# A change to a kernel

A Trainium2 kernel in raw Bass. Each change is traced through the code before it is run; then its result is given, and at the end why.

## The inputs

From the reference program:

~~~python
D_MODEL = 2048
BATCH = 1
SEQ = 256
DEPTH = 2
DEC_BATCH = 8
DEC_SEQ = 1
PAST_LEN = 2048
PAGE_SIZE = 128
RW_HD = 64
RW_W = D_MODEL // 4
RW_HEADS = RW_W // RW_HD
RW_LORA_W = 64
RW_LORA_A = 64
RW_LORA_V = 32
RW_LORA_G = 128
RW_P = 3 * RW_W + RW_LORA_W + RW_LORA_A + RW_LORA_G
RW_GN_EPS = 64e-5
RET_V = 128
RET_QK = 64
RET_W = 3 * D_MODEL // 8
RET_HEADS = RET_W // RET_V
RET_P = 2 * RET_HEADS * RET_QK + 2 * RET_W
ML_V = 128
ML_QK = 64
ML_W = D_MODEL - RW_W - RET_W
ML_HEADS = ML_W // ML_V
ML_P = 2 * ML_HEADS * ML_QK + 2 * ML_W + 2 * ML_HEADS
ML_GATE_CAP = 15.0
MIX_W = RW_W + RET_W + ML_W
P_TOTAL = RW_P + RET_P + ML_P
D_FF = ((8 * D_MODEL + 3 * 256 - 1) // (3 * 256)) * 256
CHUNK = 128
ROPE_BASE = 10000.0
LN_EPS = 1e-5
NORM_EPS = 1e-6
ALPHA = (2 * DEPTH) ** 0.25
BETA = (8 * DEPTH) ** -0.25
kernel_name = 'hymba_rwkv7_retnet_mlstm_step'
~~~

The reference program's inputs, by name, type and shape:

~~~text
x_prompt: float32 [1, 256, 2048]
x_sample: float32 [8, 1, 2048]
state_rw_shift: float32 [2, 8, 2048]
state_rw_wkv: float32 [2, 8, 8, 64, 64]
state_ret: float32 [2, 8, 6, 64, 128]
state_ml_c: float32 [2, 8, 6, 64, 128]
state_ml_n: float32 [2, 8, 6, 64]
state_ml_m: float32 [2, 8, 6]
ln0_g: float32 [2048]
ln0_b: float32 [2048]
w_in: float32 [2, 2048, 6412]
rw_mu: float32 [2, 1792]
rw_w0: float32 [2, 512]
rw_w2: float32 [2, 64, 512]
rw_a0: float32 [2, 512]
rw_a2: float32 [2, 64, 512]
rw_g2: float32 [2, 128, 512]
rw_kk: float32 [2, 512]
rw_ka: float32 [2, 512]
rw_rk: float32 [2, 512]
rw_lnx_g: float32 [2, 512]
rw_lnx_b: float32 [2, 512]
rw_v0: float32 [1, 512]
rw_v1: float32 [1, 2048, 32]
rw_vmu: float32 [1, 32]
rw_v2: float32 [1, 32, 512]
ml_ib: float32 [2, 6]
ml_fb: float32 [2, 6]
ml_norm: float32 [2, 768]
w_out: float32 [2, 2048, 2048]
ln1_g: float32 [2, 2048]
ln1_b: float32 [2, 2048]
w_gate: float32 [2, 2048, 5632]
w_up: float32 [2, 2048, 5632]
w_down: float32 [2, 5632, 2048]
ln2_g: float32 [2, 2048]
ln2_b: float32 [2, 2048]
~~~

## The kernel

This version passes the check below. Parts that the changes do not touch are left out, as marked.

~~~python
import numpy as np
import concourse.bass as bass
from concourse import mybir
F32 = mybir.dt.float32
F32R = mybir.dt.float32r
ALU = mybir.AluOpType
ACT = mybir.ActivationFunctionType
AX = mybir.AxisListType
D = 2048
SEQ, NS = 256, 8
T = SEQ + NS
TW = T + NS
TX = TW + 2
XW = -(-TX // 16) * 16
DEPTH = 2
KB = D // 128
# ... lines 17 to 31 left out
GC = 512
RING = 4
# ... lines 34 to 41 left out
TAIL = 12
# ... lines 43 to 51 left out
def constants():
    f = np.float32
    p, q = np.arange(128)[:, None], np.arange(128)[None, :]
    ident = (p == q)
# ... lines 56 to 63 left out
    masks = np.concatenate([strict, incl, neg] + [diagonal(m) for m in [first] + levels], 1).astype(f)
# ... lines 65 to 79 left out
    sel = np.zeros((32 + RW_HEADS, AH + 4, 128), f)
# ... lines 81 to 86 left out
    sums = np.concatenate([np.zeros((128, AH - 1)), np.ones((128, 1)), np.zeros((128, 127 + RW_HEADS - 2)),
                           head[:, None] == np.arange(2)[None], np.zeros((128, 126))], 1).astype(f)
    same = np.zeros((128, NS), f)
# ... lines 90 to 92 left out
    return {'c_mod8': mod8, 'c_base': base, 'c_ident2': ident2, 'c_masks': masks, 'c_rot': rot, 'c_ret': ret, 'c_gam': gam,
            'c_sel': sel.reshape(32 + RW_HEADS, -1), 'c_sums': sums}
def build(nc, a, o):
    mm, tr = nc.tensor.matmul, nc.tensor.transpose
    ds = bass.ds
    here = [-(-nc.sbuf_base // 32) * 32]
    def put(name, shape, dt=F32):
        n = int(np.prod(shape[1:])) * 4
        t = nc.alloc_sbuf_tensor_at(name, shape, dt, offset=here[0])
        here[0] += -(-n // 32) * 32
        return t
    x_at = here[0]
    xh = put("x_hi", [128, KB, XW], F32R)
    xl = put("x_lo", [128, KB, XW], F32R)
    raw = put("w_raw", [128, RING, 2, GC])
    wh = put("w_hi", [128, RING, 2, GC], F32R)
    wl = put("w_lo", [128, RING, 2, GC], F32R)
# ... lines 110 to 114 left out
    masks = put("masks", [128, 3 * 128 + 7 * 64])
    strict_incl, incl, neg = masks[:, 0:256], masks[:, 128:256], masks[:, 256:384]
    dmask = lambda i: masks[:, 384 + 64 * i:448 + 64 * i]
# ... lines 118 to 126 left out
    ident, halves, ones = (base[:, i, :] for i in range(3))
    arena = -(-here[0] // 64) * 64
    def at(name, off, shape, dt=F32):
        assert arena + off + int(np.prod(shape[1:])) * 4 <= nc.sbuf_usable_end, name
        return nc.alloc_sbuf_tensor_at(name, shape, dt, offset=arena + off)
    BLK, BLW = T * 4, TW * 4
# ... lines 133 to 154 left out
    F_R = 2 * FB * HW * 4
    F_SG = F_R + KB * BLK
    F_GU = F_SG + 4 * BLK
# ... lines 158 to 161 left out
    sg = at("sig_gate", F_SG, [128, 4, T])
# ... lines 163 to 171 left out
    P_LN = small[0]
    assert F_END + 1024 <= P_LN
    ln_s = little("ln_sum", [128, T])
    ln_m = little("ln_stat", [128, T])
    parts = at("row_parts", P_LN + T * 4, [128, T], F32R)
    prm_rows = [at("params_rows_first", F_SG, [PRM_ROWS, 128]), at("params_rows_next", F_R, [PRM_ROWS, 128])]
    prm0_tok = at("params0_rows", F_SG + 512, [32, 128])
# ... lines 179 to 211 left out
    shift_toks = [at("shift_rows_first", P_RET, [NS, D]), at("shift_rows_next", F_R + 512, [NS, D])]
    shift_out = at("shift_out", O_H + 2 * BLK, [1 + NS, D])
# ... lines 214 to 252 left out
    over_x = lambda name, off, shape: nc.alloc_sbuf_tensor_at(name, shape, F32, offset=x_at + off)
    X_L = KB * XW * 4
    gains = over_x("y_gains", 0, [128, 2, D])
    gains_s = at("y_gains_sample", F_END, [128, 2, 128])
    Y = over_x("y_tokens", X_L, [128, 2, D])
    ysm = over_x("y_sample_rows", X_L + 8 * D, [128, 128])
    ysq_s = over_x("y_sample_squares", X_L + 8 * D + 512, [128, 128])
    gcol = over_x("y_gain_columns", 8 * D, [128, 2, 128])
    mod8 = at("same_sample", P_LN, [128, 128])
    rsm = at("y_sample_columns", P_LN + 512, [128, 128])
    ycol = at("y_columns", P_LN + T * 4, [128, 46, 2])
# ... lines 264 to 272 stand in the diff
    xsq = at("x_sample_squares", 8 * D + 512, [128, 128])
    xcol = at("x_columns", 8 * D + 1024, [128, 64])
    st6 = xcol[:, 0:48].rearrange("p (t k) -> p t k", t=2)
    mv = xcol[:, 48:52].rearrange("p (t k) -> p t k", t=2)
    sd = xcol[:, 52:54]
    xm1, xnm, xm2, xsd = (xcol[:, 54 + i:55 + i] for i in range(4))
    sel_raw = at("selectors_loaded", P_RW, [128, AH + 4, 128])
    ps = nc.alloc_psum_tensor("psum", [128, 8, 512], F32)
# ... lines 281 to 286 left out
    S = Names()
# ... lines 288 to 316 left out
    def over(ap, n):
        return ap.unsqueeze(2).to_broadcast([ap.shape[0], ap.shape[1], n])
    def each(ap, m):
        return ap.unsqueeze(1).to_broadcast([ap.shape[0], m, ap.shape[1]])
# ... lines 321 to 326 left out
    def each2(ap, m):
        return ap.unsqueeze(1).unsqueeze(1).to_broadcast([ap.shape[0], m, 2, ap.shape[1]])
# ... lines 329 to 348 left out
        before = l * sum(width(p) - 1 for p in range(OPEN, IN_GROUPS + 4)) + sum(width(p) - 1 for p in range(OPEN, pos))
# ... lines 350 to 383 left out
    class Parts:
# ... lines 385 to 397 left out
        def to(self, name):
# ... lines 399 to 401 left out
            following = self.names.index(name) + 1
# ... lines 403 to 405 left out
    with block:
        @block.sync
        def _(sp):
# ... lines 409 to 412 left out
            def load(s, j, src, k0, c0):
                free(s)
                sp.dma_start(raw[:, j % RING, :, :], src[:, k0:k0 + 2, ds(c0, GC)]).then_inc(raw_loaded[j % RING], 16)
# ... lines 416 to 418 left out
            for l in range(DEPTH):
# ... lines 420 to 427 left out
                for i in range(8 * IN_GROUPS):
                    s, group, k = slab0(l, 'in') + i, IN_ORDER[i // 8], 2 * (i % 8)
                    if group == TAIL:
                        free(s)
                        rj, c0 = raw[:, s % RING], TAIL * GC
                        sp.dma_start(rj[:, :, 0:262], win[:, k:k + 2, c0:c0 + 262]).then_inc(raw_loaded[s % RING], 16)
                        sp.dma_start(rj[:, :, 288:294], win[:, k:k + 2, c0 + 262:c0 + 268]).then_inc(tail_loaded[s % RING], 16)
                        if l:
                            sp.dma_start(rj[:, :, 320:352], v1[:, k:k + 2, :]).then_inc(tail_loaded[s % RING], 16)
                    else:
                        load(s, s, win, k, GC * group)
# ... lines 439 to 482 left out
                for part in ((2, 3, 4, 0, 1), (5, 6, 7)):
                    for g in range(4):
                        for j in part:
                            load(s, s, wo, 2 * j, g * GC)
# ... lines 487 to 519 left out
                with sp.Fori(1, FF_GROUPS) as it:
                    for j in range(16):
                        load(it * 16 + (slab0(l, 'up') + j), j, wg if j < 8 else wu, 2 * (j % 8), it * GC)
                wd = a['w_down'][l].rearrange("(k p) n -> p k n", p=128)
                if l + 1 < DEPTH:
                    with sp.Fori(0, 2) as it:
                        for j in range(2 * DOWN_SLABS):
                            load(it * (2 * DOWN_SLABS) + (slab0(l, 'down') + j), j, wd, 2 * (j % DOWN_SLABS),
                                 it * (2 * GC) + GC * (j // DOWN_SLABS))
                else:
                    for j in range(4 * DOWN_SLABS):
                        load(slab0(l, 'down') + j, j, wd, 2 * (j % DOWN_SLABS), GC * (j // DOWN_SLABS))
                        if j == 28:
                            sp.wait_ge(S.x_taken, 3)
                            sp.dma_start(mod8[:, :], a['c_mod8']).then_inc(S.start_loaded, 16)
# ... lines 535 to 541 stand in the diff
                    sp.dma_start(o['y_sample'][:, 0, :].rearrange("s (b c) -> b s c", c=128), ysm[:, :]).then_inc(S.y_stored, 16)
                t, c = i // 4, GC * (i % 4)
                sp.wait_ge(S.ln_folded, 2 * DEPTH + i + (2 if i == 7 else 1))
                sp.dma_start(o['y_prompt'][0, 128 * t:128 * t + 128, c:c + GC], Y[:, t, c:c + GC]).then_inc(S.y_stored, 16)
            sp.wait_ge(S.y_stored, 16 * 9)
            sp.wait_ge(S.shift_stored, 32 * DEPTH)
            sp.wait_ge(S.rw_stored, 16 * 4 * DEPTH)
            sp.wait_ge(S.state_stored, 16 * 5 * DEPTH)
            sp.wait_ge(S.ml_stored, 16 * 10 * DEPTH)
        @block.tensor
        def _(pe):
# ... lines 553 to 634 left out
            def to_rows(src, n, w, bank0, sem):
                for b in range(n):
                    last = tr(ps[0:w, bank0 + b // 4, 128 * (b % 4):128 * (b % 4) + 128], src(b), ident)
                last.then_inc(sem, 1)
            def turn_layer(l, bank, c0):
                pe.wait_ge(S.prm_loaded, 16 * (13 * (l + 1) + l))
                pr = PRM_ROWS if l else PRM_ROWS - 4
                tr(ps[:, bank, c0:c0 + pr], prm_rows[l][0:pr, :], ident[0:pr, 0:pr])
                pe.wait_ge(S.shift_loaded, 16 * (l + 1))
                for b in range(KB):
                    last = tr(ps[:, bank + 1, c0 + 8 * b:c0 + 8 * b + 8], shift_toks[l][:, 128 * b:128 * b + 128],
                              ident[0:NS, 0:NS])
# ... lines 647 to 660 left out
            def turn_rows(blk, bank0, n):
                for b in range(n):
                    bank = ps[:, bank0 + b // 2, 256 * (b % 2):256 * (b % 2) + 256]
                    for t in range(2):
                        last = tr(bank[:, 128 * t:128 * t + 128], x_tok[:, t, 128 * (blk + b):128 * (blk + b) + 128], ident)
# ... lines 666 to 668 left out
            tr(ps[:, 0, 0:32], prm0_tok[:, :], ident[0:32, 0:32]).then_inc(S.prm0_turned, 1)
# ... lines 670 to 677 left out
            tr(ps[:, 1, 128:256], xs[:, :], ident).then_inc(S.x_turned, 1)
# ... lines 679 to 681 left out
            def attention(l, ml, n, bg):
# ... lines 683 to 686 left out
                for c in range(NCH):
# ... lines 688 to 692 left out
                    else:
                        pe.wait_ge(S.a_prepared, n + 1)
                        pe.wait_ge(S.bank_free, freed(l, IN_GROUPS - 1 if ml else IN_ORDER.index(6)))
                    for p in range(AP_):
                        tr(ps[:, 4, 128 * p:128 * p + 128], kw[:, p, CH * c:CH * c + CH], ident)
                    for h in range(AH):
                        last = tr(ps[:, 5 + h // 4, 128 * (h % 4):128 * (h % 4) + 128],
                                  vT(h)[:, CH * c:CH * c + CH], ident)
# ... lines 701 to 793 left out
            for l in range(DEPTH):
# ... lines 795 to 1001 left out
                for c in range(NCH):
                    tr(ps[:, 7, 8 * c:8 * c + AH], row(0)[:, CH * c:CH * c + CH], ident[0:AH, 0:AH])
# ... lines 1004 to 1017 left out
                tr(ps[0:AP_ * NS + AP_, 7, 0:128], mnf[:, :], ident).then_inc(S.state_turned, 1)
# ... lines 1019 to 1046 left out
            def turn(blk, bank0, n=4):
                for b in range(n):
                    for t in range(2):
                        last = tr(ps[:, bank0 + t, 128 * b:128 * b + 128], R[:, blk + b, 128 * t:128 * t + 128], ident)
                return last
            for j in range(YB):
# ... lines 1053 to 1055 left out
                if j in (30, 50, 74):
                    pe.wait_ge(S.evacuated, g0 + g)
                    last = turn(4 * (g - 1), 4 * ((g - 1) % 2))
                    if g == 3:
                        for i, name in enumerate(('ln2_g', 'ln2_b')):
                            last = tr(ps[:, 2, 128 * i:128 * i + 128], gcol[:, i, :], ident)
                    last.then_inc(S.y_turned, 1)
                if j in (2 * DOWN_SLABS, 3 * DOWN_SLABS):
                    pe.wait_ge(S.y_rows, g - 1)
                product(s + j, j, g0 + g, 2 * (j % DOWN_SLABS), FB - 1, hh, hl, T, setat=4 * (g % 2))
            pe.wait_ge(S.y_rows, 3)
            for n in range(4):
# ... lines 1068 to 1076 left out
                        mm(out, w0, hl[:, k, 0:T], start=False, stop=False)
                        last = mm(out, w0, hh[:, k, 0:T], start=False, stop=(k == FB - 1))
                last.then_inc(S.slab_used, 1)
                if n:
                    pe.wait_ge(S.ln_scaled, 10 * DEPTH + n)
                    if n == 3:
                        pe.wait_ge(S.y_rows, 4)
                    turn(11 + n, 2 * ((n - 1) % 2), 1).then_inc(S.y_turned, 1)
# ... lines 1085 to 1099 stand in the diff
            shifted(1)
            pe.wait_ge(S.ln_scaled, 10 * DEPTH + 5)
            tr(ps[:, 0, 128:256], rsm[:, :], ident).then_inc(S.y_turned, 1)
            shifted(2)
            shifted(3)
            for i, x in enumerate((sm1, sm2)):
                pe.wait_ge(S.ln_sum, 2 * DEPTH + 2 + i)
                mm(ps[:, 1, 128 + i:129 + i], mod8[:, :], x, start=True, stop=True).then_inc(S.ln_sum_all, 1)
# ... lines 1108 to 1110 left out
        def _(act):
            own = Own(act, S.act_steps)
            A = nc.scalar.activation
            def hi4(s0):
                for j in range(RING):
# ... lines 1116 to 1118 left out
                    A(wh[:, j, :, :], raw[:, j, :, :], ACT.Copy).then_inc(S.hi_ready, 1)
# ... lines 1120 to 1122 left out
            def hi1(s, turn=None):
# ... lines 1124 to 1127 left out
                A(wh[:, s % RING, :, :], raw[:, s % RING, :, :], ACT.Copy).then_inc(S.hi_ready, 1)
            def hi_in(l, i):
                turn = i // 4 - 2 * IN_ORDER.index(TAIL) if i < 8 * IN_GROUPS and IN_ORDER[i // 8] == TAIL else None
# ... lines 1131 to 1133 left out
            def behind(l, pos, plan_):
                def one(i):
                    at_, group = pos + i // 8, IN_ORDER[pos + i // 8]
                    for n in range(width(at_) if i % 8 == 7 else 0):
# ... lines 1138 to 1141 left out
                        if group < 3:
                            A(px[:, 4 * group + n, :], ps[:, n, 0:TW], ACT.Copy).then_inc(S.bank_free, 1)
                        elif group < 8:
                            A(pret[:, 4 * group - 14 + n, :], ps[:, n, 0:T], ACT.Copy).then_inc(S.bank_free, 1)
                        elif group == TAIL:
                            A(ptail[:, n, :], ps[:, n, 0:TW], ACT.Copy).then_inc(S.bank_free, 1)
                        else:
                            if group == 8 and n == 0:
                                act.wait_ge(S.a_done, 3 * l + 1)
                            A(pml[:, 4 * (group - 8) + n, :], ps[:, n, 0:T], ACT.Copy).then_inc(S.bank_free, 1)
# ... lines 1152 to 1154 left out
            act.dma_start(x_tok[:, 0:2, 0:D // 2], xp[:, :, 0:D // 2]).then_inc(S.x_loaded, 16)
            act.dma_start(x_tok[:, 0:2, D // 2:D], xp[:, :, D // 2:D]).then_inc(S.start_loaded, 16)
# ... lines 1157 to 1164 left out
            def early(n, s, gam_, bet_, ffn=None):
                def squares(q):
                    act.wait_ge(S.ln_centered, 4 * n + q + 1)
                    A(SQ[:, 4 * q:4 * q + 4, :], quarter(n, q), ACT.Square).then_inc(S.ln_squared, 1)
                def normal(i):
# ... lines 1170 to 1176 left out
                    A(xh[:, b0:b1, 0:T], Rp, ACT.Copy).then_inc(S.x_hi_ready, 1)
# ... lines 1178 to 1187 left out
                A(ln_m[:, :], ps[:, 5, 0:T], ACT.Sqrt, bias=eps[:, 0:1], scale=1.0 / D).then_inc(S.ln_std, 1)
# ... lines 1189 to 1207 left out
            def attention(l, ml, n, bg):
                for c in range(NCH):
                    bg.to(f'turn{c}')
                    act.wait_ge(S.a_turned, 2 * n + c + 1)
                    A(ktok[:, c, :], ps[:, 4, 0:384], ACT.Copy)
                    A(vtok[:, c, 0:512], ps[:, 5, :], ACT.Copy)
                    A(vtok[:, c, 512:768], ps[:, 6, 0:256], ACT.Copy).then_inc(S.a_tok, 1)
# ... lines 1215 to 1229 left out
                A(kst[:, :, :].rearrange("p a k -> p (a k)"), ps[:, 4, 0:128 * AP_], ACT.Copy).then_inc(S.a_kv_ready, 1)
# ... lines 1231 to 1258 left out
                if not ml:
                    act.wait_ge(S.bank_free, freed(l, IN_ORDER.index(7)))
                    A(rtmp[:, :, :], pret[:, 12:18, 0:T], ACT.Sigmoid).then_inc(S.a_gate, 1)
                if ml:
                    act.wait_ge(S.a_normed, n + 1)
                    A(oh[:, 10:14, :], ay[:, 0:4, :], ACT.Copy).then_inc(S.a_out_hi, 1)
                    bg.step()
                    act.wait_ge(S.a_out, n + 1)
                    A(oh[:, 14:16, :], ay[:, 4:6, :], ACT.Copy).then_inc(S.a_out_hi, 1)
                    bg.to('spread1')
                else:
# ... lines 1270 to 1272 left out
                    A(oh[:, 4:10, :], ay[:, :, :], ACT.Copy).then_inc(S.a_out_hi, 1)
# ... lines 1274 to 1279 left out
            act.dma_start(masks[:, :], a['c_masks']).then_inc(S.tables_loaded, 16)
# ... lines 1281 to 1284 left out
            def first_high(j):
                act.wait_ge(raw_loaded[j], 16)
                A(wh[:, j, :, :], raw[:, j, :, :], ACT.Copy).then_inc(S.hi_ready, 1)
# ... lines 1288 to 1294 left out
            def high_in(i):
                b0, b1 = PIECES[i]
                A(xh[:, b0:b1, 0:T], piece(0, i), ACT.Copy).then_inc(S.x_hi_ready, 1)
# ... lines 1298 to 1301 left out
            A(xsd, ps[:, 1, 1:2], ACT.Sqrt, bias=eps[:, 0:1], scale=1.0 / D).then_inc(S.ln_squared, 1)
            act.wait_ge(S.ln_centered, 1)
# ... lines 1304 to 1323 left out
            for l in range(DEPTH):
# ... lines 1325 to 1333 left out
                A(shift_out[:, :].rearrange("p (a b) -> p a b", a=4), ps[0:1 + NS, 4:8, :], ACT.Copy).then_inc(S.state_rows, 1)
# ... lines 1335 to 1349 left out
                A(gate[:, :, :], ps[:, 4:8, 0:T], ACT.Copy).then_inc(S.rw_g_taken, 1)
# ... lines 1351 to 1375 left out
                for c in range(NCH):
# ... lines 1377 to 1379 left out
                    A(tok[:, :, :], ps[:, 4:7, :], ACT.Copy).then_inc(S.rw_tok, 1)
                    for name in ('pairs', 'more', 'l'):
                        bg.to(f'{name}{c}')
                    if n == 0:
                        act.wait_ge(S.rw_v_mixed, 1)
                        A(vfirst[:, :, :], px[:, 8:12, 0:T], ACT.Copy).then_inc(S.rw_v_first, 1)
                    act.wait_ge(S.rw_l, n + 1)
                    for g, r in enumerate((upper, lower)):
                        last = A(pairs(lm[r, :, :]), halves_of(4, CH, RW_HEADS)[r, :, :, 64 * g:64 * g + 64], ACT.Copy)
                    last.then_inc(S.rw_l_kept, 1)
                    A(pairs(lmx[lower, :, :]), halves_of(4, CH, RW_HEADS)[lower, :, :, 0:64], ACT.Copy).then_inc(S.rw_l_kept, 1)
                    for lev in range(6):
                        bg.to(f'x{c}.{lev}')
                        for q in range(2):
# ... lines 1394 to 1397 left out
                            last = A(xm[r, hs, 0:w], ps[r, 4 + q, 0:4 * w].rearrange("p (h i) -> p h i", i=w), ACT.Copy)
                            if lev:
                                last = A(tm[r, hs, :], ps[r, 6 + q, 0:256].rearrange("p (h i) -> p h i", i=64), ACT.Copy)
# ... lines 1401 to 1404 left out
                    A(pairs(wsb[:, :].rearrange("p (h v) -> p h v", v=64)), halves_of(6, 64, RW_HEADS), ACT.Copy).then_inc(S.rw_w_kept, 1)
                    bg.to(f'u{c}')
                    act.wait_ge(S.rw_u, n + 1)
                    A(usb[:, :], ps[:, 4, :], ACT.Copy, scale=-1.0).then_inc(S.rw_u_kept, 1)
# ... lines 1409 to 1430 left out
                A(oh[:, 0:4, :], yt[:, :, :], ACT.Copy).then_inc(S.rw_out_hi, 1)
                def out_one(i):
                    q = i // 5
                    for n in range(4 if i % 5 == 4 else 0):
# ... lines 1435 to 1438 left out
                        A(R1[q][:, n, :], ps[:, n, 0:T], ACT.Copy).then_inc(S.bank_free, 1)
# ... lines 1440 to 1452 left out
                A(nrow[:, :], ps[0:AP_ * NS + AP_, 7, 0:128], ACT.Copy).then_inc(S.state_rows, 1)
# ... lines 1454 to 1474 left out
                else:
                    s = slab0(l, 'down')
                    for g, (j, m) in enumerate(((4, 28), (32, 20), (52, 24), (76, 12))):
# ... lines 1478 to 1482 left out
                        for t in range(2):
                            last = A(Y[:, t, GC * g:GC * g + GC], ps[:, 4 * (g % 2) + t, :], ACT.Copy)
                        if g == 2:
                            last = A(gains_s[:, :, :].rearrange("p a f -> p (a f)"), ps[:, 2, 0:256], ACT.Copy)
                        last.then_inc(S.y_rows, 1)
                    own(A(yroot, eps[:, 0:2], ACT.Sqrt))
            def last_rows(n):
                c = 3 * GC + 128 * n
                for t in range(2):
                    last = A(Y[:, t, c:c + 128], ps[:, 2 * (n % 2) + t, 0:128], ACT.Copy)
                last.then_inc(S.y_rows, 1)
            for n in range(3):
                act.wait_ge(S.y_turned, 4 + n)
                last_rows(n)
            act.wait_ge(S.ln_sum, 2 * DEPTH + 1)
# ... lines 1498 to 1504 stand in the diff
            own(A(nms, ps[:, 1, 128:129], ACT.Copy, scale=-1.0 / D))
            A(ysq_s[:, :], ysm[:, :], ACT.Square, bias=nms).then_inc(S.ln_squared, 1)
            act.wait_ge(S.ln_sum_all, 2 * DEPTH + 2)
            A(sds, ps[:, 1, 129:130], ACT.Sqrt, bias=eps[:, 0:1], scale=1.0 / D).then_inc(S.ln_std, 1)
        @block.vector
        def _(dve):
            v = nc.vector
            own = Own(dve, S.dve_steps)
            TT, TS, STT = v.tensor_tensor, v.tensor_scalar, v.scalar_tensor_tensor
# ... lines 1514 to 1520 left out
            def lo4(s0, slots=range(RING)):
                for j in slots:
                    dve.wait_ge(S.hi_ready, s0 + (j + 1))
                    TT(wl[:, j, :, :], raw[:, j, :, :], wh[:, j, :, :].bitcast(F32), ALU.subtract).then_inc(S.lo_ready, 1)
            def lo1(s):
                dve.wait_ge(S.hi_ready, s + 1)
                TT(wl[:, s % RING, :, :], raw[:, s % RING, :, :], wh[:, s % RING, :, :].bitcast(F32),
                   ALU.subtract).then_inc(S.lo_ready, 1)
            def out_part(l, i):
                s0, g0 = slab0(l, 'out'), group0(l, 'out')
                if i > 5 and i % 5 == 1 and i < OUT_A + 2:
                    q = (i - 6) // 5
                    dve.wait_ge(S.bank_free, freed(l, OUT_POS + q))
                    for x in (xh, xl):
                        own(STT(R1[q][:, :, :], x[:, 4 * q:4 * q + 4, 0:T].bitcast(F32), ALPHA, R1[q][:, :, :], ALU.mult, ALU.add))
# ... lines 1536 to 1548 left out
            def columns(src, at_):
                src = src.rearrange("p (c k) -> p k c", c=2)
                own(v.tensor_copy(xh[:, :, at_:at_ + 2], src))
                own(TT(xl[:, :, at_:at_ + 2], src, xh[:, :, at_:at_ + 2].bitcast(F32), ALU.subtract))
            def plain_low(n, q, gam_):
                dve.wait_ge(S.x_hi_ready, hi_ready0(n) + q + 1)
                for b in range(4):
                    last = STT(xl[:, 4 * q + b, 0:T], quarter(n, q)[:, b, :], gam_(4 * q + b), xh[:, 4 * q + b, 0:T].bitcast(F32),
                               ALU.mult, ALU.subtract)
                last.then_inc(S.x_ready, 1)
            def unmix(s, b0, g, z, more=None):
# ... lines 1560 to 1564 left out
                for b in range(4):
                    last = STT(z[:, b, :], ln_s[:, :], gwb[:, b, 0:1], ps[:, b0 + b, 0:T], ALU.mult, ALU.subtract)
                last.then_inc(S.evacuated, 1)
                dve.wait_ge(S.evacuated, g)
            def early(n, s, gam_, first, second, third):
# ... lines 1570 to 1573 left out
                own(TS(ln_s[:, :], ps[:, 4, 0:T], 1.0 / D, None, ALU.mult))
                for q in range(4):
                    Rq = quarter(n, q)
                    TT(Rq, Rq, each(ln_s[:, :], 4), ALU.subtract).then_inc(S.ln_centered, 1)
# ... lines 1578 to 1587 left out
                dve.wait_ge(S.ln_centered, 4 * n + 4)
# ... lines 1589 to 1591 left out
                def low(i):
                    b0, b1 = PIECES[i]
                    dve.wait_ge(S.x_hi_ready, hi_ready0(n) + 4 + i + 1)
                    TT(xl[:, b0:b1, 0:T], piece(n, i), xh[:, b0:b1, 0:T].bitcast(F32), ALU.subtract).then_inc(S.x_ready, 1)
# ... lines 1596 to 1619 left out
            def mix(l, b0, n, i):
                p, d = px[:, b0:b0 + n, :], diff[:, 0:n, :]
                if i == 0:
                    own(TT(d[:, :, 1:SEQ], p[:, :, 0:SEQ - 1], p[:, :, 1:SEQ], ALU.subtract))
                if i == 1:
                    own(TS(d[:, :, 0:1], p[:, :, 0:1], -1.0, None, ALU.mult))
                if i == 2:
                    own(TT(d[:, :, SEQ:T], p[:, :, T:TW], p[:, :, SEQ:T], ALU.subtract))
# ... lines 1628 to 1631 left out
            def behind_ret(l):
                r0 = 8 * IN_ORDER.index(0) - 8 * OPEN + 9
                def one(i):
# ... lines 1635 to 1638 left out
                    if i == r0:
                        dve.wait_ge(S.bank_free, freed(l, IN_ORDER.index(0)))
# ... lines 1641 to 1644 left out
            def residual_x(blk):
                Rb = R[:, blk:blk + 4, :]
                own(TS(Rb, xh[:, blk:blk + 4, 0:T].bitcast(F32), ALPHA, None, ALU.mult))
                own(STT(Rb, xl[:, blk:blk + 4, 0:T].bitcast(F32), ALPHA, Rb, ALU.mult, ALU.add))
# ... lines 1649 to 1654 left out
            def take_layer(l, bank, c0):
                dve.wait_ge(S.layer_turned, l + 1)
                npr = PRM_ROWS if l else PRM_ROWS - 4
                own(v.tensor_copy(prm2[:, l % 2, 0:npr], ps[:, bank, c0:c0 + npr]))
                sh = ps[:, bank + 1, c0:c0 + 128].rearrange("p (b s) -> p b s", s=NS)
                own(v.tensor_copy(xh[:, :, T:TW], sh))
                TT(xl[:, :, T:TW], sh, xh[:, :, T:TW].bitcast(F32), ALU.subtract).then_inc(S.layer_taken, 1)
# ... lines 1662 to 1668 left out
            def invert(n, sem):
# ... lines 1670 to 1672 left out
                TT(parts[32:32 + n, :], x, hi.bitcast(F32), ALU.subtract).then_inc(sem, 1)
            def attention(l, ml, n, bg):
# ... lines 1675 to 1692 left out
                of_head = pair(0, 2).unsqueeze(1).unsqueeze(3).to_broadcast([128, AP_, 2, NS])
                own(TT(ksp[:, :, :].rearrange("p a (e b) -> p a e b", b=NS), of_head,
                       k.unsqueeze(2).to_broadcast([128, AP_, 2, NS]), ALU.mult))
# ... lines 1696 to 1701 left out
                TT(vs[:, :, 2, :].rearrange("p a (e b) -> p a e b", b=NS), vsp,
                   vs[:, :, 0, :].bitcast(F32).rearrange("p a (e b) -> p a e b", b=NS), ALU.subtract).then_inc(S.a_kv_sample, 1)
# ... lines 1704 to 1731 left out
                for p in range(AP_):
# ... lines 1733 to 1738 left out
                    else:
                        STT(sam[:, p, :, :], sam[:, p, :, :], gam[:, p:p + 1], kv, ALU.mult, ALU.add).then_inc(S.a_pair_done, 1)
# ... lines 1741 to 1757 left out
                if ml:
# ... lines 1759 to 1768 left out
                    TS(mdn[:, :], mdn[:, :], 1e-36, None, ALU.max).then_inc(S.m_var, 1)
# ... lines 1770 to 1778 left out
                if ml:
                    TT(ay[:, 4:6, :], ay[:, 4:6, :], ps[:, 4:6, 0:T], ALU.mult).then_inc(S.a_out, 1)
                    bg.step()
                    for i, hs in enumerate((slice(0, 4), slice(4, 6))):
                        dve.wait_ge(S.a_out_hi, 3 * l + 2 + i)
                        TT(ol[:, 10 + hs.start:10 + hs.stop, :], ay[:, hs, :], oh[:, 10 + hs.start:10 + hs.stop, :].bitcast(F32),
                           ALU.subtract).then_inc(S.a_done, 1)
                    bg.to('spread1')
                else:
# ... lines 1788 to 1793 left out
                    TT(ol[:, 4:10, :], ay[:, :, :], oh[:, 4:10, :].bitcast(F32), ALU.subtract).then_inc(S.a_done, 1)
# ... lines 1795 to 1804 left out
            def low_in(i):
                b0, b1 = PIECES[i]
                dve.wait_ge(S.x_hi_ready, i + 1)
                TT(xl[:, b0:b1, 0:T], piece(0, i), xh[:, b0:b1, 0:T].bitcast(F32), ALU.subtract).then_inc(S.x_ready, 1)
# ... lines 1809 to 1820 left out
            last.then_inc(S.ln_centered, 1)
# ... lines 1822 to 1824 left out
            dve.sem_inc(S.ln_centered, 3)
# ... lines 1826 to 1829 left out
            TS(xs[:, :], xs[:, :], xnm, xsd, ALU.add, ALU.mult).then_inc(S.ln_scaled, 1)
# ... lines 1831 to 1850 left out
            for l in range(DEPTH):
# ... lines 1852 to 1909 left out
                dve.wait_ge(S.bank_free, freed(l, IN_ORDER.index(1)))
# ... lines 1911 to 1922 left out
                TS(namid[:, :, :], mid, DECAY, None, ALU.mult).then_inc(S.rw_cum, 1)
# ... lines 1924 to 1926 left out
                TS(ln_s[0:RW_HEADS, :], ps[0:RW_HEADS, 4, 0:T], 1e-24, None, ALU.max).then_inc(S.rw_kk_ss, 1)
# ... lines 1928 to 1938 left out
                if l:
                    dve.wait_ge(S.bank_free, freed(l, IN_ORDER.index(2)))
# ... lines 1941 to 1947 left out
                    dve.wait_ge(S.bank_free, freed(l, IN_ORDER.index(TAIL)))
# ... lines 1949 to 1951 left out
                    STT(ptail[r, 2, 0:T], diff[r, 0, :], vmu[r, :], ptail[r, 2, 0:T], ALU.mult, ALU.add).then_inc(S.rw_v_in, 1)
# ... lines 1953 to 1967 left out
                if l == 0:
                    dve.wait_ge(S.bank_free, freed(l, IN_ORDER.index(2)))
# ... lines 1970 to 1982 left out
                for c in range(NCH):
# ... lines 1984 to 2004 left out
                    STT(tm[:, :, :], tm[:, :, :], -1.0, each(ident2[:, :], RW_HEADS), ALU.mult, ALU.add).then_inc(S.rw_t_first, 1)
                    for lev in range(6):
# ... lines 2007 to 2017 left out
                        for q in range(2):
# ... lines 2019 to 2021 left out
                            if lev == 5:
                                yx = ps[upper, 6 + q, 0:256].rearrange("p (h i) -> p h i", i=64)
                                TS(ym[upper, hs, 64:128], yx, -1.0, None, ALU.mult).then_inc(S.rw_inverted, 1)
                            else:
                                yx = ps[:, 6 + q, 0:128].rearrange("p (h b i) -> p h b i", h=4, i=2 << lev)
                                y = ym[:, hs, 0:64].rearrange("p h (b t i) -> p h b t i", t=2, i=2 << lev)[:, :, :, 1, :]
                                TT(y, y, yx, ALU.subtract).then_inc(S.rw_masked, 1)
                    for name in ('w', 'u', 'out'):
# ... lines 2030 to 2033 left out
                        if c and name == 'w':
                            dve.wait_ge(S.bank_free, freed(l, IN_ORDER.index(TAIL)))
                            dve.wait_ge(S.mlb_loaded, 32 * (l + 1))
                            own(TS(mlb2[:, :], mlb[:, :], 1.0 / CAP, None, ALU.mult))
# ... lines 2038 to 2054 left out
                then(TT(srw[:, :, :, :], srw[:, :, :, :], wsam[:, :, :].unsqueeze(3).to_broadcast([128, 4, NS, 64]), ALU.mult))
# ... lines 2056 to 2060 left out
                own(TT(srw[:, :, :, :], srw[:, :, :, :], s1t[:, :, :, :], ALU.subtract))
# ... lines 2062 to 2072 left out
                STT(row(0), row(0), CAP, row(2), ALU.mult, ALU.subtract).then_inc(S.m_rows_c, 1)
# ... lines 2074 to 2085 left out
                for c in range(NCH):
                    cs = slice(CH * c, CH * c + CH)
                    then(v.tensor_tensor_scan(row(3)[:, cs], row(0)[:, cs], row(0)[:, cs], mcol[:, :] if c else 0.0, ALU.max, ALU.max))
                    if c + 1 < NCH:
                        then(TT(mcol[:, :], row(2)[:, CH * c + CH - 1:CH * c + CH], row(3)[:, CH * c + CH - 1:CH * c + CH], ALU.add))
                        then(v.tensor_copy(row(4)[:, CH * c + CH:CH * c + 2 * CH], mcol[:, :].to_broadcast([AH, CH])))
                TT(row(3)[:, SEQ:T], row(0)[:, SEQ:T], row(4)[:, SEQ:T], ALU.max).then_inc(S.m_rows_m, 1)
                own(TS(mparts[:, :, :], masks[:, 0:3 * T].rearrange("p (a t) -> p a t", t=T), 0.0, None, ALU.mult))
                bg.to('gn')
                dve.wait_ge(S.rw_gn_sum, 2 * l + 1)
                STT(yt[:, :, :], ps[:, 4:8, 0:T], -1.0 / RW_HD, yt[:, :, :], ALU.mult, ALU.add).then_inc(S.rw_gn_c, 1)
                dve.wait_ge(S.m_rows_m, l + 1)
                then(v.tensor_copy(mparts[0:AH, 0, :], row(3)))
                then(TT(mparts[32:32 + AH, 0, :], row(3), mparts[0:AH, 0, :].bitcast(F32), ALU.subtract))
# ... lines 2100 to 2102 left out
                for c in range(NCH):
                    cs = slice(CH * c, CH * c + CH)
                    then(TS(row(1)[:, cs], row(0)[:, cs], row(3)[:, CH * c + CH - 1:CH * c + CH], None, ALU.subtract))
                then(TT(row(1)[:, SEQ:T], row(0)[:, SEQ:T], row(3)[:, SEQ:T], ALU.subtract))
                TT(row(4), row(4), row(3), ALU.subtract).then_inc(S.m_rows_x, 1)
# ... lines 2108 to 2113 left out
                for b in range(4):
                    last = STT(yt[:, b, :], yt[:, b, :], col(l, 'rw_lnx_g', b), bonus[:, b, :], ALU.mult, ALU.add)
# ... lines 2116 to 2119 left out
                TT(ol[:, 0:4, :], yt[:, :, :], oh[:, 0:4, :].bitcast(F32), ALU.subtract).then_inc(S.rw_done, 1)
# ... lines 2121 to 2123 left out
                own(TS(pml[:, AP_:2 * AP_, 0:T], pml[:, AP_:2 * AP_, 0:T], 0.125, None, ALU.mult))
                dve.wait_ge(S.m_rows_e, l + 1)
                TT(mparts[32:32 + AH, 1, :], row(4), mparts[0:AH, 1, :].bitcast(F32), ALU.subtract)
                TT(mparts[32:32 + AH, 2, :], row(1), mparts[0:AH, 2, :].bitcast(F32), ALU.subtract).then_inc(S.m_rows_x, 1)
# ... lines 2128 to 2130 left out
                negm = neg.unsqueeze(1).unsqueeze(1).to_broadcast([128, AH, NCH, CH])
                TT(ssb[:, :, :, :].rearrange("p c h i -> p h c i"), negm,
                   ps[:, 4:7, :].rearrange("p a (e c i) -> p (a e) c i", c=NCH, i=CH), ALU.subtract).then_inc(S.m_exp_in, 1)
# ... lines 2134 to 2158 left out
                def gate_b():
                    dve.wait_ge(S.gate_sig, l * FF_GROUPS + 1)
                    for b in range(4):
                        last = STT(gu[:, b, :], gu[:, b, :], gwb[:, b, 1:2], sg[:, b, :], ALU.subtract, ALU.mult)
                    own(last)
                def up_a():
                    unmix(s1 + 16, 4, g1 + 2, sg)
                    own(TT(sg[:, :, :], sg[:, :, :], each(ln_m[:, :], 4), ALU.mult))
                    for b in range(4):
                        last = STT(gu[:, b, :], sg[:, b, :], gwb[:, b, 1:2], gu[:, b, :], ALU.subtract, ALU.mult)
# ... lines 2169 to 2172 left out
                    TT(hl[:, 0:4, 0:T], gu[:, :, :], hh[:, 0:4, 0:T].bitcast(F32), ALU.subtract).then_inc(S.hidden_ready, 1)
                early(2 * l + 1, s1, lambda b: col(l, 'ln1_g', b), gate_a, gate_b, up_a)
                dve.wait_ge(S.ml_stored, 160 * (l + 1))
                def hidden(it, turn=False):
# ... lines 2177 to 2192 left out
                    TT(hl[:, ds(it * 4, 4), 0:T], gu[:, :, :], hh[:, ds(it * 4, 4), 0:T].bitcast(F32), ALU.subtract).then_inc(S.hidden_ready, 1)
# ... lines 2194 to 2219 left out
                    columns(cols(l, 'ln2_g', 2 * KB), TW)
                    own(v.memset(gu[:, :, :], 0.0))
                    down(slab0(l, 'down'), 0, g, True)
                    down(slab0(l, 'down') + 2 * DOWN_SLABS, 8, g + 2, True)
            s, g0 = slab0(DEPTH - 1, 'down'), group0(DEPTH - 1, 'down')
            l = DEPTH - 1
            def gained(c0, c1):
# ... lines 2227 to 2233 stand in the diff
                    lo4(s + 44, range(3))
# ... lines 2235 to 2240 stand in the diff
                    own(last)
                if k in (20, 40, 64):
                    i = (20, 40, 64).index(k)
                    Rb = R[:, 4 * i:4 * i + 4, :]
# ... lines 2245 to 2254 stand in the diff
                    own(ins)
                    gained(GC * q, GC * q + GC)
            for n in range(4):
                dve.wait_ge(S.slab_used, s + YB + n + 1)
                Rb = R[:, 12 + n, :]
                TT(Rb, Rb, ps[:, 4 + n, 0:T], ALU.add).then_inc(S.ln_scaled, 1)
                if n == 2:
                    dve.wait_ge(S.y_rows, 5)
                    for t in range(2):
                        ins = v.bn_stats(yst[:, t, 18:24], Y[:, t, 3 * GC:3 * GC + 256])
                    own(ins)
                    gained(3 * GC, 3 * GC + 256)
            dve.wait_ge(S.y_rows, 6)
            for t in range(2):
                v.bn_stats(yst[:, t, 24:30], Y[:, t, 3 * GC + 256:3 * GC + 384])
            dve.wait_ge(S.y_turned, 7)
            for t in range(2):
                ins = v.bn_stats(yst[:, t, 30:36], ps[:, 2 + t, 0:128])
            own(ins)
            for t in range(2):
                last = v.bn_aggr(ymv[:, t, :], yst[:, t, :])
            last.then_inc(S.ln_sum, 1)
            dve.wait_ge(S.ln_scaled, 10 * DEPTH + 4)
# ... lines 2278 to 2284 stand in the diff
                t, c = i // 4, GC * (i % 4)
                dve.wait_ge(S.y_turned, (9, 10, 12, 13, 14, 15, 16, 17)[i])
                STT(Y[:, t, c:c + GC], Y[:, t, c:c + GC], ysd[:, t:t + 1], ps[:, 4 + i % 4, :], ALU.mult, ALU.add).then_inc(S.ln_folded, 1)
                if i == 1:
                    dve.wait_ge(S.y_rows, 9)
                    v.tensor_reduce(sm1, ysm[:, :], AX.X, ALU.add).then_inc(S.ln_sum, 1)
                if i == 3:
                    dve.wait_ge(S.ln_squared, 8 * DEPTH + 1)
                    v.tensor_reduce(sm2, ysq_s[:, :], AX.X, ALU.add).then_inc(S.ln_sum, 1)
                if i == 6:
                    dve.wait_ge(S.ln_std, 2 * DEPTH + 2)
                    own(v.reciprocal(sds, sds))
                    own(STT(ysm[:, :], ysm[:, :], nms, gains_s[:, 0, :], ALU.add, ALU.mult))
                    STT(ysm[:, :], ysm[:, :], sds, gains_s[:, 1, :], ALU.mult, ALU.add).then_inc(S.ln_folded, 1)
# ... lines 2299 to 2302 left out
_OUTS = [('y_prompt', (1, SEQ, D)), ('y_sample', (NS, 1, D)),
         ('p_shift', (DEPTH, 1, D)), ('p_wkv', (DEPTH, 1, RW_HEADS, RW_HD, RW_HD)), ('p_ret', (DEPTH, 1, AH, 64, AV)),
         ('p_mlc', (DEPTH, 1, AH, 64, AV)), ('p_mln', (DEPTH, 1, AH, 64)), ('p_mlm', (DEPTH, 1, AH)),
         ('s_shift', (DEPTH, NS, D)), ('s_wkv', (DEPTH, NS, RW_HEADS, RW_HD, RW_HD)), ('s_ret', (DEPTH, NS, AH, 64, AV)),
# ... lines 2307 to 2322 left out
~~~

## The check

Each version is built for the chip and then run in the instruction-level simulator with its race detector on. The run must end, and the outputs must be finite and agree with the reference within bounds. A version can fail by a data race, a semaphore race, a deadlock, NaN or inf, wrong values, a read of memory that it has not written, or a refusal by the build. The simulator fills memory that was never written with NaN and refuses most reads of bytes that still belong to an earlier tile.

## Change 1, to the kernel above

~~~diff
--- before.py
+++ after.py
@@ -264,9 +264,13 @@
     yst = ycol[:, 0:36, :].rearrange("p a b -> p (a b)").rearrange("p (t k) -> p t k", t=2)
     ymv, ysd, yroot = ycol[:, 36:38, :], ycol[:, 38, :], ycol[:, 39, :]
     sm1, nms, sm2, sds = (ycol[:, 40 + i, 0:1] for i in range(4))
-    ymr = ycol[:, 44:46, :]
-    yrow = over_x("y_mean_rows", 8 * D + 1024, [2, 256])
-    gain_rows = at("y_gain_rows", F_SG, [2, D])
+    nmr = ycol[:, 44, :]
+    ymr = at("y_mean_columns", P_LN + T * 4 + 384, [128, 2, 35], F32R)
+    nhi = at("y_mean_rounded", P_LN + T * 4 + 704, [128, 2], F32R)
+    yrow = nc.alloc_sbuf_tensor_at("y_mean_rows", [35, 256], F32R, offset=x_at + 8 * D + 1024)
+    gain_raw = at("y_gain_rows", F_SG, [35, D])
+    gain_rows = at("y_gain_parts", F_SG, [35, D], F32R)
+    gain_hi = nc.alloc_sbuf_tensor_at("y_gain_rounded", [35, GC], F32R, offset=x_at + X_L + 12 * GC)
     YB = 4 * DOWN_SLABS - 4
     x_tok = at("x_rows", 0, [128, 2, D])
     xs = at("x_sample_rows", 8 * D, [128, 128])
@@ -535,7 +539,8 @@
                             for i, name in enumerate(('ln2_g', 'ln2_b')):
                                 row_ = a[name][l].rearrange("(o d) -> o d", o=1).to_broadcast([128, D])
                                 sp.dma_start(gains[:, i, :], row_).then_inc(S.start_loaded, 16)
-                                sp.dma_start(gain_rows[i:i + 1, :], a[name][l].rearrange("(o d) -> o d", o=1)).then_inc(S.start_loaded, 16)
+                                for r in ((0, 2, 32, 34), (1, 33))[i]:
+                                    sp.dma_start(gain_raw[r:r + 1, :], a[name][l].rearrange("(o d) -> o d", o=1)).then_inc(S.start_loaded, 16)
             for i in range(8):
                 if i == 7:
                     sp.wait_ge(S.ln_folded, 2 * DEPTH + 8)
@@ -1085,15 +1090,15 @@
             pe.wait_ge(S.ln_scaled, 10 * DEPTH + 4)
             pe.wait_ge(S.y_rows, 5)
             turn(15, 2, 1).then_inc(S.y_turned, 1)
-            pe.wait_ge(S.start_loaded, 128)
+            pe.wait_ge(S.start_loaded, 192)
             def shifted(i):
                 if i >= 4:
                     pe.wait_ge(S.ln_folded, 2 * DEPTH + i - 3)
-                mm(ps[:, 4 + i % 4, :], yrow[0:2, 128 * (i // 4):128 * (i // 4) + 128], gain_rows[0:2, GC * (i % 4):GC * (i % 4) + GC],
+                mm(ps[:, 4 + i % 4, :], yrow[:, 128 * (i // 4):128 * (i // 4) + 128], gain_rows[:, GC * (i % 4):GC * (i % 4) + GC],
                    start=True, stop=True).then_inc(S.y_turned, 1)
             pe.wait_ge(S.ln_centered, 8 * DEPTH + 1)
             for t in range(2):
-                last = tr(ps[0:2, 1, 256 + 128 * t:384 + 128 * t], ymr[:, t, :], ident)
+                last = tr(ps[0:35, 1, 256 + 128 * t:384 + 128 * t], ymr[:, t, :].bitcast(F32), ident)
             last.then_inc(S.y_turned, 1)
             pe.wait_ge(S.y_rows, 8)
             shifted(0)
@@ -1498,7 +1503,7 @@
             A(ysd, ymv[:, :, 1], ACT.Sqrt, bias=eps[:, 0:1]).then_inc(S.ln_std, 1)
             last_rows(3)
             act.wait_ge(S.y_turned, 8)
-            A(yrow[0:2, :], ps[0:2, 1, 256:512], ACT.Copy).then_inc(S.y_rows, 1)
+            A(yrow[:, :], ps[0:35, 1, 256:512], ACT.Copy).then_inc(S.y_rows, 1)
             act.wait_ge(S.y_turned, 11)
             A(ysm[:, :], ps[:, 0, 128:256], ACT.Copy).then_inc(S.y_rows, 1)
             act.wait_ge(S.ln_sum_all, 2 * DEPTH + 1)
@@ -2227,7 +2232,14 @@
                 for t in range(2):
                     last = TT(Y[:, t, c0:c1], Y[:, t, c0:c1], gains[:, 0, c0:c1], ALU.mult)
                 own(last)
-            own(v.memset(ymr[:, :, 1], 1.0))
+            over2 = lambda x: x.unsqueeze(2).to_broadcast([128, 2, 2])
+            def gain_parts(c0):
+                own(v.tensor_copy(gain_hi[:, :], gain_raw[:, c0:c0 + GC]))
+                own(TT(gain_rows[32:35, c0:c0 + GC], gain_raw[32:35, c0:c0 + GC], gain_hi[32:35, :].bitcast(F32), ALU.subtract))
+                own(v.tensor_copy(gain_rows[0:3, c0:c0 + GC], gain_hi[0:3, :].bitcast(F32)))
+            zeros = masks[:, 0:70].rearrange("p (t k) -> p t k", t=2)
+            own(TS(ymr[:, :, :], zeros, 0.0, None, ALU.mult))
+            own(TS(ymr[:, :, 1:34:32], zeros[:, :, 0:2], 0.0, 1.0, ALU.mult, ALU.add))
             for k in range(4, 4 * DOWN_SLABS, 4):
                 lo4(s + k, (3,) if k == 44 else range(RING))
                 if k == 40:
@@ -2235,6 +2247,7 @@
                 if k <= 16:
                     residual_x(k - 4)
                 if k == 16:
+                    own(v.memset(gain_raw[:, :], 0.0))
                     dve.sem_inc(S.x_taken, 1)
                     for i, name in enumerate(('ln2_g', 'ln2_b')):
                         last = v.tensor_copy(gcol[:, i, :].rearrange("p (b s) -> p b s", s=NS), over(cols(l, name, KB), NS))
@@ -2245,10 +2258,12 @@
                     dve.wait_ge(S.slab_used, s + DOWN_SLABS * (i + 1))
                     TT(Rb, Rb, ps[:, 4 * (i % 2):4 * (i % 2) + 4, 0:T], ALU.add).then_inc(S.evacuated, 1)
                     dve.wait_ge(S.evacuated, g0 + i + 1)
+                if k in (52, 56, 60, 72):
+                    gain_parts(GC * (52, 56, 60, 72).index(k))
                 if k in (48, 68, 80):
                     q = (48, 68, 80).index(k)
                     if q == 0:
-                        dve.wait_ge(S.start_loaded, 128)
+                        dve.wait_ge(S.start_loaded, 192)
                     dve.wait_ge(S.y_rows, q + 1)
                     for t in range(2):
                         ins = v.bn_stats(yst[:, t, 6 * q:6 * q + 6], Y[:, t, GC * q:GC * q + GC])
@@ -2278,7 +2293,10 @@
             v.tensor_copy(rsm[:, :].rearrange("p (b s) -> p b s", s=NS), R[:, :, SEQ:T]).then_inc(S.ln_scaled, 1)
             dve.wait_ge(S.ln_std, 2 * DEPTH + 1)
             own(v.reciprocal(ysd, ysd))
-            STT(ymr[:, :, 0], ymv[:, :, 0], -1.0, ysd, ALU.mult, ALU.mult).then_inc(S.ln_centered, 1)
+            own(STT(nmr, ymv[:, :, 0], -1.0, ysd, ALU.mult, ALU.mult))
+            own(v.tensor_copy(nhi[:, :], nmr))
+            v.tensor_copy(ymr[:, :, 0:33:32], over2(nhi[:, :].bitcast(F32)))
+            TT(ymr[:, :, 2:35:32], over2(nmr), over2(nhi[:, :].bitcast(F32)), ALU.subtract).then_inc(S.ln_centered, 1)
             dve.wait_ge(S.y_rows, 7)
             gained(3 * GC + 256, 4 * GC)
             for i in range(8):
~~~

### Trace

1. Hunks, in order.
 - Tiles: `nmr` is column 44 of `ycol`. `ymr` is [128,2,35] F32R at P_LN+T*4+384, and `nhi` is [128,2] F32R at +704. `yrow` grows to [35,256] F32R. `gain_raw` (F32) and `gain_rows` (F32R) share F_SG. `gain_hi` is [35,512] F32R at X_L+6144.
 - Sync: six row DMAs replace two, on `start_loaded`.
 - Tensor: wait 192, 35-row F32R products into banks 4 to 7, and transposes into `ps[0:35,1,256:512]`.
 - Scalar: copies 35 rows into `yrow`, `y_rows` to 8.
 - Vector: `gain_parts`, constants in `ymr`, a memset at k=16, parts at k=52, 56, 60 and 72, wait 192 at k=48, and a high/low split before `ln_centered`.

2. Sizes. T = 264, TW = 272, TX = 274, XW = 288, so X_L = 16*288*4 = 18432. D_FF = 22*256 = 5632, FB = 44, DOWN_SLABS = 22. The loop runs k = 4 to 84 and YB = 84.

3. Small tiles. `ycol` takes 46*2*4 = 368 bytes, so `ymr` at 384 ends at 384+280 = 664, and `nhi` takes 704 to 712. `parts` spans 1056 bytes from the same base. The old `ymr` memset wrote within bytes 352 to 368 there at the same point of the vector stream. Readers of `parts` and `ln_m` take rows across all of T, so widening the written columns meets no new reader among the printed ones. `mod8` and `rsm` end at P_LN+1024, below T*4 = 1056.

4. `yrow` starts at 16384+1024 = 17408 and ends at 18432 = X_L exactly. `gcol` ends at 17408. No overlap with either.

5. `gain_raw` takes 8192 bytes from F_SG, while `sg` plus `gu` take 8448. The old tile had the same column range on two partitions. Could the memset at k=16 hit live gate data on partitions 2 to 34? The vector engine consumed `gu` last in `TT(hl[...], gu, hh...)`, which needs the copy into `hh` first, and `sg` was its own input. By k=16 those are earlier on its queue, and `gu` is cleared for reuse only in the other layer's branch. No live reader is printed.

6. Does the memset race with the row DMAs? `own(v.memset(gain_raw...))` stands before `dve.sem_inc(S.x_taken, 1)`. The sync engine runs `sp.wait_ge(S.x_taken, 3)` at j=28 before all of these DMAs. The old code already needed this increment, since `gains` overwrites `x_hi`, which `residual_x(12)` reads at k=16. `own` holds the increment until the memset is complete. Ordered.

7. Semaphore arithmetic. Old: 128 = 8 DMAs, of which `mod8`, two `gains` and two rows are 5, leaving 3 earlier. New: 3+1+2+6 = 12, and 12*16 = 192. Both waits were raised to 192, which is the full total, so no partial mix of DMA increments can satisfy them. The Trainium skill's DMA page states that only the full count shows that all data has landed; here the full count is awaited. The vector engine waits at k=48 for DMAs issued at j=28, and the sync engine needs nothing later before issuing them, so no cycle appears.

8. `gain_hi` covers X_L+6144 to X_L+8192, which is `Y[:,0,1536:2048]`. Old contents are `xl`: its reads ended with `residual_x`, and tensor reads ended before `slab_used` s+22, awaited at k=20. Who writes those Y columns? `last_rows(0)` first, after `y_turned` 4. That turn needs `ln_scaled` 10*DEPTH+1, from a vector instruction after the loop. The last `gain_parts` (k=72) ends with an `own` copy, so its read is finished. Groups 0 to 2 of Y use columns 0 to 1535 of t=0, and t=1 begins at byte 8192. No clash.

9. One `gain_parts` trip, k=52, c0=0. The wait at k=48 has passed. All 35 raw rows are written: rows 0,1,2,32,33,34 by DMA, the rest by memset. `gain_hi` = rounded rows. Rows 32 to 34 become raw minus high, in place elementwise, both inputs starting at partition 32. Rows 0 to 2 become high. Rows 3 to 31 remain zero. k=56, 60 and 72 give c0 = 512, 1024 and 1536, so all 2048 columns are treated.

10. Coefficients. `0:33:32` gives 0 and 32 (mean high), `1:34:32` gives 1 and 33 (one), `2:35:32` gives 2 and 34 (mean low). Gain rows are g,b,g high and g,b,g low. The sum is (mh+ml)(gh+gl)+bh+bl. Correct, with zeros facing zeros on rows 3 to 31, so no NaN arises there. The zero source is `masks[:,0:70]`, and the passing code multiplies `masks[:, 0:3*T]` by 0.0 in the same way, so it is finite.

11. Vector tail. `nmr` and `nhi` are each under `own` before they are read. The copy into `ymr[...0:33:32]` carries no increment; the following `TT` does. The Trainium skill gives the vector queue as strict FIFO, and the flush between operations puts the copy before the later completion. The two instructions write different columns, and neither reads the other's output. The shapes are [128,2,2] on both sides.

12. PSUM bank 1. The output now reaches partitions 32 to 34, a second quadrant. `last_rows(2)` reads banks 0 and 1 on all partitions, before the `ln_std` that the vector engine awaits before `ln_centered`. `last_rows(3)` uses banks 2 and 3. The scalar read waits for `y_turned` 8, and the later bank-1 products follow `y_rows` 9 through `ln_sum`. No pair is unordered.

13. Product operands. `yrow` is written whole, [35,256], by the scalar engine in F32R. Contraction is 35, output 512 fp32, one bank. `gain_rows` is complete long before `ln_centered`. Would the build object that rows 3 to 31 were zeroed under the F32 name `gain_raw`? Under `gain_rows`, every printed writer outputs F32R. Zero is exactly representable, and the bytes are written. The Trainium skill does not say whether a producer check follows addresses, so this stays a residual risk. The transposes read `ymr` bitcast to F32 with the F32 `ident`, so the dtypes match.

14. Weighing. No race, miscount or wrong coefficient was found. The riskiest new access is `gain_hi` inside Y, closed by `ln_scaled` 10*DEPTH+1 before the fourth turn. The aliased memset feeding an F32R operand is second. The forecast is that the version will pass, with a build refusal the main alternative.

Verdict before the run: it passes the check (chance of passing: 77 in 100).

### Result

The version read memory that it had not written, or went out of bounds.

~~~text
RuntimeError: Attempt to read data for sbuf tensor y_gain_parts_177 (id: 134) accessed memory that's potentially conflicting with
  - y_gain_rows_176 (line 131, 
~~~

## Trying a fix

The message, cut after "(line 131, ", says a read through `y_gain_parts_177` met bytes still held by `y_gain_rows_176`; line 131 is the allocation inside `at`. Both tiles start at F_SG. The new `memset` writes all 35 rows as `gain_raw`. `gain_parts` then writes `gain_rows` only on rows 32 to 34 and 0 to 2, so rows 3 to 31 keep the earlier owner until `shifted` reads all 35. Step 13 asked about these rows but expected at most a build refusal. The `gain_rows[0:3, ...]` line leaves rows 3 to 31 out. A repair must write the 29 zero rows as `gain_rows` after `gain_raw` is read. `gain_hi` already holds their zeros, so widening this copy suffices, while an early memset of `gain_rows` would take bytes from `gain_raw`.

~~~diff
--- before.py
+++ after.py
@@ -2237,5 +2237,5 @@
                 own(v.tensor_copy(gain_hi[:, :], gain_raw[:, c0:c0 + GC]))
                 own(TT(gain_rows[32:35, c0:c0 + GC], gain_raw[32:35, c0:c0 + GC], gain_hi[32:35, :].bitcast(F32), ALU.subtract))
-                own(v.tensor_copy(gain_rows[0:3, c0:c0 + GC], gain_hi[0:3, :].bitcast(F32)))
+                own(v.tensor_copy(gain_rows[0:32, c0:c0 + GC], gain_hi[0:32, :].bitcast(F32)))
             zeros = masks[:, 0:70].rearrange("p (t k) -> p t k", t=2)
             own(TS(ymr[:, :, :], zeros, 0.0, None, ALU.mult))
~~~

Rows 0 to 31 and 32 to 34 now make 35, and four trips of 512 columns make 2048, so every byte that `shifted` reads is written as `gain_rows`. `gain_raw` is read into `gain_hi` before each copy, under `own`. No tile, wait or count changes. The remaining risk is a fault hidden behind this one, such as the two unwaited interleaved writes to `ymr` or the rounded products; a pass is likely. Chance of passing: 86 in 100.

The patched version passed the check.

The run confirms the ownership cause and that widening the copy to rows 0 to 31 closes it; the patched version was not run on a chip. The patch only quiets the check, since the product reads the same values with it as without it, and it gives up nothing of the change. The cause's "A repair must write the 29 zero rows as `gain_rows` after `gain_raw` is read" is too strong: with `gain_parts` reading only the loaded rows of `gain_raw`, an earlier write would serve.

## Why change 1 failed

The deciding rule is the check's own statement: most reads of bytes that still belong to an earlier tile are refused, here even though their values are the intended zeros.

Before the change, `gain_rows` was one [2, D] tile. Two row DMAs filled both of its rows under that name, and `shifted` read just those rows, so every byte that it read had last been written under that name, although older tiles such as `sg` share the address.

Rows 3 to 31 held ordered zeros before the patch and hold zeros after it, so ownership changes and the values do not.

On a chip. Only the checker objects to this; by the code and the pages no harm to the result on a chip follows (not run).

The trace in hindsight. Step 13 met the place and let it go. It asked whether "rows 3 to 31 were zeroed under the F32 name `gain_raw`" would draw an objection from the build, then answered "Zero is exactly representable, and the bytes are written". That treats ownership as a question of dtype. Listing the writers of `gain_rows` by row, against a read of 0:35, decides it. Step 9 had already said "Rows 3 to 31 remain zero" without asking under which name. Step 14 ranked this second and named the wrong kind of failure, a build refusal.

Step 11 gives a weak reason for an order that the check accepts. The Trainium skill's Vector engine page calls the flush a start-to-start gap, not a data-visibility fence, so the flush does not prove that the earlier copy to `ymr` has landed when the later `TT` signals. The order itself is not shown to be wrong: the passing kernel already puts one increment on the last of several vector instructions, as after its two `bn_aggr`, and the pair stays in the patched version, which passed.

To carry over. When a change lays two tensor names over the same bytes and rewrites them only in part, list for each read the rows last written under that same name; for most reads a zero fill through the other name does not count for this checker.
